# A change to a kernel

A Trainium2 kernel in Tile. Each change is traced through the code before it is run; then its result is given, and at the end why.

## The inputs

From the reference program:

~~~python
D_MODEL = 2048
BATCH = 1
SEQ = 256
DEPTH = 2
DEC_BATCH = 8
DEC_SEQ = 4
PAST_LEN = 2048
PAGE_SIZE = 128
N_MIX_LAYERS = (DEPTH + 1) // 2
N_SSM_LAYERS = DEPTH // 2
GLA_HEADS = 4
GLA_DK = D_MODEL // 16
GLA_DV = D_MODEL // 8
GLA_RANK = 16
GLA_LOGIT_NORM = 16.0
RET_HEADS = 4
RET_DK = D_MODEL // 16
RET_DV = D_MODEL // 8
GLA_KEY = GLA_HEADS * GLA_DK
GLA_VAL = GLA_HEADS * GLA_DV
RET_KEY = RET_HEADS * RET_DK
RET_VAL = RET_HEADS * RET_DV
D_MIX = GLA_VAL + RET_VAL
IN_COLS = 2 * GLA_KEY + 2 * GLA_VAL + GLA_RANK + 2 * RET_KEY + 2 * RET_VAL
CHUNK = 16
ROPE_BASE = 10000.0
S5_GROUP = 16
S5_GROUPS = D_MODEL // S5_GROUP
S5_STATE = 64
D_FF = 4 * D_MODEL
EPS = 1e-6
kernel_name = "hybrid_gla_retnet_s5_adaln_step"
~~~

The reference program's inputs, by name, type and shape:

~~~text
x_prompt: float32 [1, 256, 2048]
x_sample: float32 [8, 4, 2048]
state_gla: float32 [1, 8, 4, 128, 256]
state_ret: float32 [1, 8, 4, 128, 256]
state_s5_re: float32 [1, 8, 128, 64]
state_s5_im: float32 [1, 8, 128, 64]
c_prompt: float32 [1, 2048]
c_sample: float32 [8, 2048]
w_ada: float32 [2, 2, 2048, 6144]
b_ada: float32 [2, 2, 6144]
norm_pre: float32 [2, 2, 2048]
norm_post: float32 [2, 2, 2048]
w_in_mix: float32 [1, 2048, 6160]
w_gla_gk: float32 [1, 16, 512]
b_gla_gk: float32 [1, 512]
gla_head_norm: float32 [1, 4, 256]
ret_head_norm: float32 [1, 4, 256]
w_out_mix: float32 [1, 2048, 2048]
s5_lam_re: float32 [1, 128, 64]
s5_lam_im: float32 [1, 128, 64]
s5_log_dt: float32 [1, 128]
s5_b_re: float32 [1, 128, 64, 16]
s5_b_im: float32 [1, 128, 64, 16]
s5_c_re: float32 [1, 128, 16, 64]
s5_c_im: float32 [1, 128, 16, 64]
s5_d: float32 [1, 2048]
w_glu_a: float32 [1, 2048, 2048]
w_glu_b: float32 [1, 2048, 2048]
w_mlp_up: float32 [2, 2048, 8192]
w_mlp_down: float32 [2, 8192, 2048]
~~~

## The kernel

This version passes the check below. Parts that the changes do not touch are left out, as marked.

~~~python
import math
from contextlib import ExitStack
import numpy as np
import concourse.bass as bass
import concourse.tile as tile
from concourse import mybir
F32 = mybir.dt.float32
F32R = mybir.dt.float32r
I32 = mybir.dt.int32
AF = mybir.ActivationFunctionType
OP = mybir.AluOpType
AX = mybir.AxisListType
PSUM = bass.MemoryType.PSUM
D = 2048
NP = 256
NB, TS = 8, 4
NT = NP + NB * TS
# ... lines 18 to 32 left out
def _tables():
# ... lines 34 to 36 left out
    smp = col - NP
    for n, size in enumerate((256, 128, 64, 32, 16)):
        m = np.where(col < NP, col % size != 0, smp % TS != 0)
# ... lines 40 to 42 left out
    i = np.arange(NP)[None, :]
    caus = np.concatenate([i >= j, (i >= j + 128)[:, 128:]], axis=1)
# ... lines 45 to 51 left out
    for h in range(H):
# ... lines 53 to 57 left out
        dec = np.concatenate([i - j, (i - j - 128)[:, 128:]], axis=1)
# ... lines 59 to 64 left out
    pos = np.where(col < NP, col, PAST + smp % TS).astype(np.float32)
    ang = (pos[None, :] * inv[:, None]).astype(np.float64)
    cs, sn = np.cos(ang), np.sin(ang)
    for n, f in enumerate((1.0, DK ** -0.5)):
        t[C_ROT + n, :half, :NT] = cs * f
        t[C_ROT + n, half:, :NT] = cs * f
        t[C_ROT + n, :half, NT:] = sn * f
        t[C_ROT + n, half:, NT:] = -sn * f
    own = np.where(col < NP, 1, 2 + smp // TS)
# ... lines 74 to 84 left out
def _prep(a):
    a = {k: np.asarray(v) for k, v in a.items()}
    o = {}
    x = np.concatenate([a["x_prompt"].reshape(NP, D), a["x_sample"].reshape(NB * TS, D)], axis=0)
    o["xT"] = x.T.reshape(16, 128, NT).transpose(1, 0, 2)
    c = np.concatenate([a["c_prompt"], a["c_sample"]], axis=0)
# ... lines 91 to 94 left out
    o["g_in"] = _gran(np.concatenate([w[:, s:e] for s, e in cols], axis=1))
# ... lines 96 to 106 left out
    o["vec"] = np.concatenate([_feat(a["b_ada"]), _feat(a["norm_pre"]), _feat(a["norm_post"]), _feat(a["s5_d"]),
                               _feat(a["b_gla_gk"])], axis=1)
    hn = np.concatenate([a["gla_head_norm"][0], a["ret_head_norm"][0]], axis=0)
    o["hn"] = np.broadcast_to(hn.reshape(1, 4, 512), (128, 4, 512)).transpose(1, 0, 2)
    hs = np.zeros((128, 2, DV), np.float32)
    for k in range(2):
        hs[:, k] = np.repeat(hn[4 * k:4 * k + 4], 32, axis=0)
# ... lines 114 to 116 left out
    rep = np.repeat(a["s5_log_dt"][0][:, None], 64, axis=1)
    o["s5v"] = np.stack([v.reshape(NPAIR, 128).T for v in (rep, a["s5_lam_re"][0], a["s5_lam_im"][0])], axis=1)
    o["s5s"] = np.stack([a[k][0].reshape(NB, NPAIR, 128).transpose(2, 1, 0) for k in ("state_s5_re", "state_s5_im")],
                        axis=1)
    bn = np.zeros((2, 64, 4, 2, 16, 16), np.float32)
    cz = np.zeros((16, 4, 2, 64, 2, 2, 16), np.float32)
    for ri, (bk, ck) in enumerate((("s5_b_re", "s5_c_re"), ("s5_b_im", "s5_c_im"))):
# ... lines 124 to 130 left out
    o["idn"] = np.eye(128, dtype=np.float32)
# ... lines 132 to 138 left out
def build(tc, nc, d):
    mm = nc.tensor.matmul
    V, A, G = nc.vector, nc.scalar, nc.gpsimd
    E_ = mybir.EngineType
    es = ExitStack()
    const = es.enter_context(tc.tile_pool(name="const", bufs=1))
    rawp = es.enter_context(tc.tile_pool(name="raw", bufs=3))
    wp = es.enter_context(tc.tile_pool(name="w", bufs=4))
    c2p = es.enter_context(tc.tile_pool(name="c2", bufs=53))
    sp = es.enter_context(tc.tile_pool(name="small", bufs=3))
    mmp = es.enter_context(tc.tile_pool(name="mmp", bufs=2, space=PSUM))
# ... lines 150 to 158 left out
    def c2(name="c", dt=F32, shape=(128, 2, NT)):
        return c2p.tile(list(shape), dt, name=nm(name), tag="c2")
    def pair():
        return mmp.tile([128, 2, 512], F32, name=nm("mm"), tag="mm")
    def bank(shape=(128, 512)):
        return bp.tile(list(shape), F32, name=nm("b"), tag="b")
    cpad = ep.tile([128, 16, 50], F32, name="cpad")
    G.memset(cpad, 0.0)
# ... lines 167 to 171 left out
    idn = const.tile([128, 128], F32, name="idn")
    nc.sync.dma_start(idn, d["idn"])
# ... lines 174 to 178 left out
    def mod(n, l, s):
        if (n, l, s) not in mods:
            mods[n, l, s] = sp.tile([128, 16, 9], F32, name=nm(f"mod{n}"), tag=f"mod{n}", bufs=3 if n == "G" else 2)
        return mods[n, l, s]
    def load(src):
        raw = rawp.tile([128, 4, 512], F32, name=nm("raw"), tag="raw")
        nc.sync.dma_start(raw, src)
        return raw
    def split_w(raw, n=2, lo=(None, None)):
        out = []
        for hf in range(n):
            r = raw[:, 2 * hf:2 * hf + 2]
            wh = wp.tile([128, 2, 512], F32R, name=nm("wh"), tag="wh")
            A.copy(wh, r)
            wl = wp.tile([128, 2, 512], F32R, name=nm("wl"), tag="wl")
            (lo[hf] or V).tensor_sub(wl, r, wh.bitcast(F32))
            out.append((wh, wl))
        return out
    def split_a(t):
        hi = c2("hi", F32R)
        A.copy(hi, t)
        lo = c2("lo", F32R)
        V.tensor_sub(lo, t, hi.bitcast(F32))
        return hi, lo
    def gran_mm(ps, halves, pr, acts, first, last, part=None):
        nk = len(acts)
        for k4 in range(nk) if part is None else (2 * part, 2 * part + 1):
            n = halves[0][0].shape[1]
            wh, wl = halves[k4 // n]
            hi, lo = acts[k4]
            for c in range(2):
                cs = slice(128 * (2 * pr + c), 128 * (2 * pr + c) + 128)
                o = ps[:, c, :NT]
# ... lines 212 to 217 stand in the diff
        slot, kg = divmod(n, 4)
        for k4 in range(4):
            mm(ps[32 * k4:32 * k4 + 32, :], cpad[:, 4 * kg + k4, 18 - 9 * slot:50 - 9 * slot],
               raw[k4] if isinstance(raw, list) else raw[:, k4, :],
               start=n == 0, stop=n == 4 * len(blocks) - 1, tile_position=(0, 32 * k4))
    def ada_src(blocks, n):
        l, s, nb = blocks[n // 4]
        return d["g_ada"][l, s, nb, n % 4]
    def ada_end(ps, blocks):
        ev = c2("adae", shape=(128, 512))
        A.copy(ev, ps)
        yield
        pt = bank()
        for c in range(4):
            nc.tensor.transpose(pt[:, 128 * c:128 * c + 128], ev[:, 128 * c:128 * c + 128], idn)
        yield
        red = ep.tile([128, 4, 32], F32, name=nm("adar"), tag="adar", bufs=1)
        V.tensor_reduce(red, pt.rearrange("p (c j m) -> p c m j", c=4, j=4), axis=AX.X, op=OP.add)
        for slot, blk in enumerate(blocks):
            ada_out(blk, red[:, :, 9 * slot:9 * slot + 9])
        yield
    def ada_out(blk, v):
# ... lines 240 to 244 left out
        sl = slice(4 * eb, 4 * eb + 4)
# ... lines 246 to 250 left out
        if nb < 8:
            w = vec[:, V_PRE + g0:V_PRE + g0 + 4][:, :, None].to_broadcast([128, 4, 9])
            V.scalar_tensor_tensor(mod("A", l, s)[:, sl, :], t, 1.0, w, op0=OP.add, op1=OP.mult)
        else:
            w = vec[:, V_POST + g0:V_POST + g0 + 4][:, :, None].to_broadcast([128, 4, 9])
            V.tensor_mul(mod("G", l, s)[:, sl, :], t, w)
    def ada_group(blocks):
        ps = bank()
        for n in range(4 * len(blocks)):
            raw = load(ada_src(blocks, n))
            ada_mm(ps, blocks, n, raw)
            if n < 4 * len(blocks) - 1:
                yield
        for _ in ada_end(ps, blocks):
            pass
        yield 0
    def quarters(n):
        while True:
            if n > 0:
                yield [c2("adaw", shape=(128, 512)) for _ in range(4)]
            else:
                yield rawp.tile([128, 4, 512], F32, name=nm("raw"), tag="raw")
            n -= 1
    def ada_stream(groups, raws, depth=0, pre=2):
        cnt = [0]
        src = iter([ada_src(g, n) for g in groups for n in range(4 * len(g))])
        held = []
        def ahead():
            if depth and cnt[0] >= depth and held:
                return
            cnt[0] += 1
            s_ = next(src, None)
            if s_ is not None:
                raw = next(raws)
                if isinstance(raw, list):
                    for k4, t in enumerate(raw):
                        nc.sync.dma_start(t, s_[:, k4])
                else:
                    nc.sync.dma_start(raw, s_)
                held.append(raw)
        for _ in range(pre):
            ahead()
        yield 2
        tail = iter(())
        for k, g in enumerate(groups):
            ps = bank()
            for n in range(4 * len(g)):
                ada_mm(ps, g, n, held.pop(0))
                ahead()
                yield 1
                if next(tail, "end") == "end":
                    ended.add(k - 1)
            tail = ada_end(ps, g)
        for _ in tail:
            yield 0
        ended.add(len(groups) - 1)
    ended = set()
    def drain(gen, n=10 ** 9):
        for _ in range(n):
            if next(gen, "end") == "end":
                break
    def newton(r, v):
# ... lines 313 to 315 left out
        V.scalar_tensor_tensor(r, t, 1.5, r, op0=OP.add, op1=OP.mult)
    msq = sp.tile([128, NT], F32, name="msq", tag="msq", bufs=1)
    class Stat:
        def __init__(self, n_add=6):
            self.n, self.k, self.m = n_add, 0, 0
            self.acc = self.ps = self.due = None
        def total(self, t, end):
            self.ps = self.ps or bank((128, NT))
            for c in range(2):
                mm(self.ps, ones, t[:, c, :], start=self.m == 0 and c == 0, stop=end and c == 1)
            self.m += 1
        def add(self, t):
# ... lines 328 to 336 left out
            if self.k == 1:
                self.acc = sq
            else:
                V.tensor_add(self.acc, self.acc, sq)
            if self.k == self.n:
                self.put(self.acc)
# ... lines 343 to 356 left out
    def smp(t):
        return t[:, :, NP:].rearrange("p c (b t) -> p c b t", t=TS)
# ... lines 359 to 364 left out
    def h_mod(t, p, l, s, act=False):
        mA, mB = mod("A", l, s), mod("B", l, s)
        for c in range(2):
            ch = 2 * p + c
            if act and c <= act - 1:
                A.activation(t[:, c, :NP], t[:, c, :NP], AF.Identity, bias=mB[:, ch, 0:1], scale=mA[:, ch, 0:1])
            else:
                V.tensor_scalar(t[:, c, :NP], t[:, c, :NP], mA[:, ch, 0:1], mB[:, ch, 0:1], op0=OP.mult, op1=OP.add)
# ... lines 373 to 378 left out
    class Sub:
        def __init__(self, l, s, last=False, keep=1):
            self.keep = keep
            self.g = mod("G", l, s)
            self.st = Stat()
            self.y, self.last = {}, last
            self.ps, self.due = None, []
            self.n = 0
        def weights(self):
            self.sel = cst(C_SEL)
            self.w = [c2("gs", shape=(128, 16, 32)), c2("gx", shape=(128, 16, 32))]
            for w in self.w:
                G.memset(w, 0.0)
            G.memset(self.w[0][:, :, 0:1], 1.0)
            G.tensor_mul(self.w[0][:, :, 1:10], self.g, self.g)
            G.tensor_copy(self.w[1][:, :, 1:10], self.g)
        def add(self, p, t):
            if self.last:
                self.st.add(t)
# ... lines 398 to 403 left out
            G.tensor_mul(t[:, :, :NP], t[:, :, :NP], self.g[:, 2 * p:2 * p + 2, 0:1].to_broadcast([128, 2, NP]))
            G.tensor_mul(smp(t), smp(t), modc(self.g, p))
            self.y[p] = t
        def cross(self, keep=0):
            self.ps = self.ps or bank((128, NT))
            while len(self.due) > keep:
                p, *ts = self.due.pop(0)
                for k in range(2):
                    for c in range(2):
                        q = 2 * k + c
                        mm(self.ps[32 * q:32 * q + 32, :], self.w[k][:, 2 * p + c, :], ts[k][:, c, :], start=self.n == 0,
                           stop=self.n == 7, tile_position=(0, 32 * q))
                self.n += 1
        def finish(self, fill=None, prep=(None, None), hold=False, more=1):
            step = (lambda n=1: drain(fill, n)) if fill else (lambda n=1: None)
            with tc.manual_schedule(engines={E_.PE, E_.DVE, E_.Activation, E_.Pool}):
# ... lines 420 to 422 left out
                if not self.last:
                    self.cross()
                    part = c2("part", shape=(128, NT))
                    V.tensor_mul(part, self.ps, self.sel[:, :NT])
                    self.st.ps = bank((128, NT))
                    mm(self.st.ps, self.sel[:, NT:NT + 128], part, start=True, stop=True)
                    sums = pair()
                    mm(sums[:, 1, :NT], self.sel[:, NT + 128:NT + 256], part, start=True, stop=True)
                    mm(sums[:, 0, :NT], ones[64:], part[64:], start=True, stop=True, tile_position=(64, 0))
# ... lines 432 to 435 left out
                if self.last:
                    rp = bank((128, NT))
                    A.copy(rp, r1)
                    for n, p in enumerate((0, 1, 2, 3, 4, 5, 6, 7)):
                        t = self.y[p]
                        if n % 3 == 2 or n == 7:
                            z = pair()[:, :, :NT]
                            V.tensor_mul(z, t, bc2(rp))
                            V.tensor_add(x[p], x[p], z)
                        else:
                            V.tensor_mul(t, t, bc2(rp))
                            G.tensor_add(x[p], x[p], t)
# ... lines 448 to 452 left out
                V.scalar_tensor_tensor(a, sums[:, 0, :NT], 2.0, a, op0=OP.mult, op1=OP.add)
                V.tensor_mul(a, a, r1)
                V.scalar_tensor_tensor(msq, a, 1.0 / D, msq, op0=OP.mult, op1=OP.add)
# ... lines 456 to 462 left out
            def update(p):
                t = self.y.pop(p)
# ... lines 465 to 467 left out
    class Mlp:
        def __init__(self, l):
            self.l, self.hv, self.raw = l, {}, {}
            self.prep = (self.prep0, self.prep1)
        def w(self, kg):
            self.raw[kg] = load(d["g_up"][self.l, 0, kg])
        def split(self, kg):
            self.hv[kg] = split_w(self.raw.pop(kg))
        def split_far(self, kg):
            raw, out = self.raw.pop(kg), []
            for k in range(4):
                wh, wl = c2("wh", F32R, shape=(128, 1, 512)), c2("wl", F32R, shape=(128, 1, 512))
                A.copy(wh, raw[:, k:k + 1])
                V.tensor_sub(wl, raw[:, k:k + 1], wh.bitcast(F32))
                out.append((wh, wl))
            self.hv[kg] = out
        def before(self, n, far=7):
# ... lines 485 to 493 left out
        def prep0(self):
            raw = self.raw[1]
            self.hv[1] = []
            for hf in range(2):
                wh = wp.tile([128, 2, 512], F32R, name=nm("wh"), tag="wh")
                A.copy(wh, raw[:, 2 * hf:2 * hf + 2])
                self.hv[1].append((wh, wp.tile([128, 2, 512], F32R, name=nm("wl"), tag="wl")))
        def prep1(self, hf=0):
            wh, wl = self.hv[1][hf]
            V.tensor_sub(wl, self.raw[1][:, 2 * hf:2 * hf + 2], wh.bitcast(F32))
            if hf:
                del self.raw[1]
        def head(self, r, update, fill):
            l, acts, hs, his, ps = self.l, [], {}, {}, [None, None]
            def ahead(k):
# ... lines 509 to 511 left out
                if 0 <= k - 1 < 8:
                    lo = c2("lo", F32R)
                    V.tensor_sub(lo, hs.pop(k - 1), his[k - 1].bitcast(F32))
                    acts.extend(chunks([(his.pop(k - 1), lo)]))
                if k < 8:
                    h_mod(hs[k], k, l, 1, act=2)
                    his[k] = c2("hi", F32R)
                    A.copy(his[k], hs[k])
            with tc.manual_schedule(engines={E_.PE, E_.DVE, E_.Activation, E_.Pool}):
                for kg in range(4):
                    for k in ((0, 1, 2), (3, 4), (5, 6), (7, 8))[kg]:
                        ahead(k)
                        if k == 0:
                            self.prep1(1)
                    for pr in range(2):
                        if kg == 0:
                            ps[pr] = pair()
                        gran_mm(ps[pr], self.hv[kg], pr, acts[4 * kg:4 * kg + 4], kg == 0, kg == 3)
                    drain(fill, 1)
            self.hv.clear()
            return acts, ps
# ... lines 533 to 539 stand in the diff
            due = [0.0]
            def fill_in(rate):
                due[0] += rate
                while due[0] > 0:
                    due[0] -= next(fill, None) or 1
            def w_load(i):
                if i < len(slots):
                    k, u, n = slots[i]
# ... lines 548 to 554 stand in the diff
                    t = c2("relu")
# ... lines 556 to 561 stand in the diff
                w_load(1)
                w_split(0)
                hidden(0, ps)
                for i, (k, u, n) in enumerate(slots):
                    w_load(i + 2)
                    if i == len(slots) - 6 and not last:
                        sub.weights()
                    w_split(i + 1)
                    if k == "up":
                        for pr in range(2):
                            if n == 0:
                                ps[pr] = pair()
                            gran_mm(ps[pr], hv[i], pr, acts[4 * n:4 * n + 4], n == 0, n == 3)
                            fill_in(0.28 if side else 0.3)
                        if n == 3:
                            hidden(u, ps)
                        if side:
                            drain(side, 1)
# ... lines 580 to 592 stand in the diff
            if after:
                drain(after, 1)
            return sub.finish(after, prep, hold, more)
    x = []
    xsaves = [None, tc.dram_tile([128, 16, NT], F32, name="xsave")]
    def x_load(src, p):
        t = c2("x")
        nc.sync.dma_start(t, src[:, 2 * p:2 * p + 2, :])
        return t
    st = Stat(7)
    first = ada_group([(0, 0, 0), (0, 0, 4)])
    for n in range(8):
        if n < 4:
            x += [x_load(d["xT"], p) for p in (2 * n, 2 * n + 1)]
        if 2 <= n < 6:
            for p in (2 * n - 4, 2 * n - 3):
                st.add(x[p])
        if n == 6:
            r = st.rstd(keep=True)
        drain(first, 1)
    drain(first)
    def kgran_(hv, acts, acc, u, first, done=None):
        for pr in range(2):
            ps = pair()
            gran_mm(ps, hv, pr, acts, True, True)
            yield
            pi = 2 * u + pr
            if first:
                acc[pi] = c2("acc")
                A.copy(acc[pi], ps[:, :, :NT])
            else:
                V.tensor_add(acc[pi], acc[pi], ps[:, :, :NT])
            if done:
                done(pi, acc[pi])
            yield
# ... lines 628 to 630 left out
    def ada_raws():
        while True:
            yield rawp.tile([128, 4, 512], F32, name=nm("raw"), tag="raw")
            yield ap.tile([128, 4, 512], F32, name=nm("raw"), tag="raw2", bufs=1)
    groups = [[(0, 0, kb), (0, 0, 4 + kb)] for kb in (1, 2, 3)] + [[(0, 0, 8), (0, 0, 9)], [(0, 0, 10), (0, 0, 11)]]
    groups += [[(0, 1, 0), (0, 1, 4), (0, 1, 1)], [(0, 1, 5), (0, 1, 2), (0, 1, 6)], [(0, 1, 3), (0, 1, 7)]]
    cond = ada_stream(groups, ada_raws())
# ... lines 638 to 640 left out
    def projected(pi, t):
        full.add(pi)
        if GG <= pi < GG + 4 or pi >= RG:
            A.activation(t, t, AF.Silu)
    at = c2
# ... lines 646 to 651 left out
    def blocks(t, size):
        return t[:, :, :NP].rearrange("p c (n two s) -> p c n two s", two=2, s=size)
    def gla_log(hp, wgk):
        lt = at("l")
        for c in range(2):
            lg = bank((128, NT))
            h = 2 * hp + c
            mm(lg, wgk[:, 128 * h:128 * h + 128], glr, start=True, stop=True)
# ... lines 660 to 662 left out
        A.activation(g, g, AF.Exp, scale=-1.0)
        A.activation(g, g, AF.Ln, bias=ones[:, 0:1])
        V.scalar_tensor_tensor(g, lt, 0.0, g, op0=OP.min, op1=OP.subtract)
        return g
    def gla_smp(gs):
# ... lines 668 to 682 left out
        for hp in range(2):
            hs = slice(2 * hp, 2 * hp + 2)
            V.tensor_mul(t[:, 0, hs], t[:, 0, hs], proj[GQ + hp][:, :, NP:])
            for n in (1, 2):
                V.tensor_mul(t[:, n, hs], t[:, n, hs], proj[GK + hp][:, :, NP:])
        return t, dec
    def gla_elem(hp, g, o):
# ... lines 690 to 692 left out
        def cum(n):
# ... lines 694 to 697 left out
            V.tensor_tensor_scan(flat(t), mask.pop(n), flat(g), 0.0, op0=OP.mult, op1=OP.add)
            return t
        yield 1.5
        P_ = slice(0, NP)
        t = cum(4)
        qa = at("qa", shape=(128, 2, NP))
        A.activation(qa, t[:, :, P_], AF.Exp, scale=1.0 / 16)
        V.tensor_mul(qa, qa, q[:, :, P_])
        ka = at("ka", shape=(128, 2, NP))
        A.activation(ka, t[:, :, P_], AF.Exp, scale=-1.0 / 16)
        V.tensor_mul(ka, ka, k[:, :, P_])
        kb = at("kb", shape=(128, 2, NP))
# ... lines 710 to 712 left out
        A.activation(kb, kb, AF.Exp, scale=1.0 / 16)
# ... lines 714 to 716 left out
        for n, size in ((1, 128), (2, 64), (3, 32)):
            t = cum(n)
            tb = blocks(t, size)
            nb = NP // (2 * size)
            ev = tb[:, :, :, 0]
            V.tensor_sub(ev, tb[:, :, :, 0, size - 1:size].to_broadcast([128, 2, nb, size]), ev)
            A.activation(t[:, :, :NP], t[:, :, :NP], AF.Exp, scale=1.0 / 16)
# ... lines 724 to 728 left out
        tp = t[:, :, :NP]
        V.tensor_sub(tp, t[:, :, NP - 1:NP].to_broadcast([128, 2, NP]), tp)
        A.activation(tp, tp, AF.Exp, scale=1.0 / 16)
        V.tensor_mul(tp, tp, k[:, :, :NP])
        o["ke"] = t
        yield 1.5
    def ret_elem(hp, o):
        for n, key, src in ((0, "q", proj[RQ + hp]), (1, "k", proj[RK + hp])):
            rot = cst(C_ROT + n)
            yield
            cs = rot[:, :NT]
# ... lines 740 to 743 left out
            V.tensor_mul(r_, src, bc2(cs))
            V.tensor_add(r_, r_, t)
            o[key] = r_
    def gla_att(h, o):
        c = h % 2
        ps = bank((128, 384))
# ... lines 750 to 752 left out
        def blk(k_, q_, j0, m, i0, n):
            p0, off = loc(j0)
            mm(ps[p0:p0 + m, i0 + off:i0 + off + n], k_[:, c, j0:j0 + m], q_[:, c, i0:i0 + n],
               start=True, stop=True, tile_position=(0, p0))
# ... lines 757 to 767 left out
    def ret_att(h, o):
        c = h % 2
        ps = bank((128, 384))
        mm(ps[:, :256], o["k"][:, c, 0:128], o["q"][:, c, 0:256], start=True, stop=True)
        mm(ps[:, 256:], o["k"][:, c, 128:256], o["q"][:, c, 128:256], start=True, stop=True)
        t = at("att", shape=(128, 384))
        V.tensor_mul(t, ps, o["dm"].pop(h))
        return t
    def rstd_small(ss, n, scale):
        v = ap.tile([128, n], F32, name=nm("sv"), tag="sv", bufs=2)
        V.tensor_scalar(v, ss, scale, EPS, op0=OP.mult, op1=OP.add)
# ... lines 779 to 784 left out
        V.tensor_scalar(s_, s_, -0.5, 1.5, op0=OP.mult, op1=OP.add)
        V.tensor_mul(r_, r_, s_)
        return r_
    def head_norm(kind, o_ps, out, gains):
        n = len(o_ps)
        if kind == 0:
            ss = ap.tile([128, n], F32, name=nm("hs"), tag="hs", bufs=2)
            for i, o_ in enumerate(o_ps):
                A.activation(out[i], o_, AF.Square, accum_out=ss[:, i:i + 1])
            r_ = rstd_small(ss, n, 1.0 / DV)
            for i, o_ in enumerate(o_ps):
# ... lines 796 to 798 left out
        for i, o_ in enumerate(o_ps):
# ... lines 800 to 803 left out
        for i, o_ in enumerate(o_ps):
# ... lines 805 to 809 left out
    def samples(kind, qs, ks, kos, dec):
# ... lines 811 to 814 left out
        ps = bank((32, 512))
        for h in range(4):
            nc.tensor.transpose(ps[:, 128 * h:128 * h + 128], kos(h // 2)[:, h % 2], idn)
# ... lines 818 to 820 left out
        else:
            for h in range(4):
                hs = slice(128 * h, 128 * h + 128)
# ... lines 824 to 829 left out
        ps = bank((32, 128))
# ... lines 831 to 879 left out
        for gb in range(4):
# ... lines 881 to 885 left out
            for h in range(4):
# ... lines 887 to 898 left out
                G.dma_start(dst[gb][:, h], st[h])
# ... lines 900 to 904 left out
        for h in range(4):
            mm(os_[32 * h:32 * h + 32, :], ats[:, 32 * h:32 * h + 32],
               vst[h // 2].bitcast(F32)[0:64, 256 * (h % 2):256 * (h % 2) + 256], start=False, stop=True,
               tile_position=(0, 32 * h))
        gn = ap.tile([128, DV], F32, name=nm("gns"), tag="gns", bufs=1)
        nc.sync.dma_start(gn, d["hns"][:, kind, :])
        on = ap.tile([128, DV], F32, name=nm("ons"), tag="ons", bufs=1)
        head_norm(kind, [os_], [on], gn)
        yield 3
        pt = bank((128, 2, 128))
        for c in range(2):
            nc.tensor.transpose(pt[:, c, :], on[:, 128 * c:128 * c + 128], idn)
        for h in range(4):
            t = proj[gates[kind] + h][:, :, NP:]
            V.tensor_mul(t, pt[:, :, 32 * h:32 * h + 32], t)
        ready.add(kind)
        yield
    def head(kind, h, o, gn):
# ... lines 923 to 925 left out
        pv = bank((128, 2, DV))
        for jb in range(2):
            for dv in range(2):
                nc.tensor.transpose(pv[:, jb, 128 * dv:128 * dv + 128], v[:, dv, 128 * jb:128 * jb + 128], idn)
        vt = at("vt", shape=(128, 2, DV))
        A.copy(vt, pv)
        yield 2
        pk = bank((128, 2, 128))
        ke = o["ke"] if kind == 0 else o["k"]
        for jb in range(2):
            nc.tensor.transpose(pk[:, jb, :], ke[:, h % 2, 128 * jb:128 * jb + 128], idn)
        kt = ap.tile([128, 2, 128], F32, name=nm("ket"), tag="ket", bufs=2)
        if kind == 0:
            A.copy(kt, pk)
# ... lines 940 to 942 left out
        po = bank((128, 2, DV))
        mm(po[:, 0, :], att[:, 0:128], vt[:, 0, :], start=True, stop=True)
        mm(po[:, 1, :], att[:, 128:256], vt[:, 0, :], start=True, stop=False)
        mm(po[:, 1, :], att[:, 256:384], vt[:, 1, :], start=False, stop=True)
        on = at("on", shape=(128, 2, DV))
        head_norm(kind, [po[:, 0, :], po[:, 1, :]], [on[:, 0, :], on[:, 1, :]], gn)
        yield 2
        pf = bank((128, DV))
        for jb in range(2):
            mm(pf, kt[:, jb, :], vt[:, jb, :], start=jb == 0, stop=jb == 1)
        sf = at("sf", shape=(128, DV))
        A.copy(sf, pf)
        G.dma_start(d["o_glap" if kind == 0 else "o_retp"][h], sf)
        pt = bank((128, 2, NP))
        for ib in range(2):
            for c in range(2):
                nc.tensor.transpose(pt[:, c, 128 * ib:128 * ib + 128], on[:, ib, 128 * c:128 * c + 128], idn)
        V.tensor_mul(mrg[:, :, :NP], pt, mrg[:, :, :NP])
# ... lines 961 to 966 left out
    def gla_start():
        wgk = at("wgk", shape=(128, 512))
        nc.sync.dma_start(wgk, d["w_gk4"])
        for _ in range(8):
# ... lines 971 to 973 left out
        yield from need(GK, 4)
        gla["t"], gla["dec"] = gla_smp(gla["g"])
        yield
    def gla_samples():
        t = gla["t"]
        f = [lambda hp, n=n: t[:, n, 2 * hp:2 * hp + 2] for n in range(3)]
        yield from samples(0, f[0], f[1], f[2], gla["dec"])
    def gla_heads():
        for hp in range(2):
# ... lines 983 to 985 left out
            yield from gla_elem(hp, gla["g"][hp], o)
            yield from need(GV + 2 * hp, 2)
            yield from need(GG + 2 * hp, 2)
            for c in range(2):
                yield from head(0, 2 * hp + c, o, gn[:, c, :])
    els = [{}, {}]
    def ret_start():
        yield from need(RQ, 4)
        for hp in range(2):
            yield from ret_elem(hp, els[hp])
        yield
    def ret_samples():
        f = [lambda hp, n=n: els[hp][n][:, :, NP:] for n in "qk"]
        yield from samples(1, f[0], f[1], f[1], None)
    def ret_heads():
        for hp in range(2):
            yield from need(RV + 2 * hp, 2)
            yield from need(RG + 2 * hp, 2)
# ... lines 1004 to 1007 left out
            for c in range(2):
                yield from head(1, 2 * hp + c, els[hp], gn[:, c, :])
    slots = [("g_in", u, kb, 1, 1, kb == 0, 0) for kb in range(2) for u in range(8)]
# ... lines 1011 to 1014 left out
    raws, hvs = {}, {}
    def w_load(i):
        if i < len(slots):
            k, u, kb = slots[i][:3]
            raws[i] = load(d[k][u, kb])
    def w_split(i):
        if i < len(slots):
            hvs[i] = split_w(raws.pop(i), 2, (None, G))
# ... lines 1023 to 1031 left out
    def low_rank(kb):
        gp = bank((128, NT))
        for pp in range(2):
            t = hts.pop(2 * kb + pp)
            for c in range(2):
                j = 2 * pp + c
                mm(gp[32 * j:32 * j + 32, :], wglr[:, 4 * kb + j, :], t[:, c, :], start=True, stop=True,
                   tile_position=(0, 32 * j))
# ... lines 1040 to 1052 left out
    def step(g, n=1):
        for _ in range(n):
            next(g, None)
    def need(first, n):
        while not all(pi in full for pi in range(first, first + n)):
            yield
    def attention():
        yield from gla_start()
        yield from gla_heads()
        busy.append(0)
        yield from gla_samples()
        busy.clear()
        yield from ret_start()
        yield from ret_heads()
        busy.append(1)
        yield from ret_samples()
        busy.clear()
    sub = Sub(0, 0)
    yacc, late, oacts, ps = {}, [], {}, [None, None]
    att = attention()
    m = Mlp(0)
    with tc.manual_schedule(engines={mybir.EngineType.PE, mybir.EngineType.SP}):
# ... lines 1075 to 1079 left out
        for i, (k, u, kb, start, stop, init, fin) in enumerate(slots):
            inp = k == "g_in"
            w_load(i + 2)
            if i == OUT + 6:
                sub.weights()
# ... lines 1085 to 1093 left out
            if i + 1 in (OUT, OUT + 8):
                for nkb in ((0, 1) if i + 1 == OUT else (2, 3)):
                    while 2 * nkb + 1 not in mixed or nkb // 2 not in ready:
                        step(att)
                    oacts[nkb] = chunks([split_a(mixed.pop(2 * nkb + n)) for n in range(2)])
            hv = hvs.pop(i)
            acts = chunks(hops[kb]) if inp else oacts[kb]
            acc = proj if inp else yacc
            for pr in range(2):
                pi = 2 * u + pr
                if start:
                    ps[pr] = pair()
                gran_mm(ps[pr], hv, pr, acts, start, stop, 0)
                fill_in(i)
                gran_mm(ps[pr], hv, pr, acts, start, stop, 1)
                if stop:
                    o_ = ps[pr][:, :, :NT]
                    if init:
                        acc[pi] = c2("acc")
                        A.copy(acc[pi], o_)
                    else:
                        V.tensor_add(acc[pi], acc[pi], o_)
                    if fin and inp:
                        projected(pi, acc[pi])
                    elif fin:
                        late.append(pi)
                fill_in(i)
            if i in (6, 14, 15):
                n = {6: 1, 14: 2, 15: 3}[i]
                while n - 1 not in ended:
                    next(cond)
                make_block(n)
            while len(late) > 2:
                pi = late.pop(0)
                sub.add(pi, yacc[pi])
        while late:
            pi = late.pop(0)
            sub.add(pi, yacc[pi])
# ... lines 1132 to 1138 stand in the diff
    MAGIC = 1.5 * 2.0 ** 23
    s5n = {}
    for n in ("mag4", "l4r", "l4i", "nl4i"):
        s5n[n] = const.tile([128, NPAIR], F32, name=f"s5{n}")
    s5end = const.tile([128, 2, NPAIR], F32, name="s5end")
    s5w = const.tile([128, 2, NPAIR], F32, name="s5w")
    s5tab = tc.dram_tile([16, 128, 2, 256], F32, name="s5tab")
    s5b = tc.dram_tile([16, 128, 4, 2, 128], F32, name="s5b")
    s5c = tc.dram_tile([8, 4, 128, 512], F32, name="s5c")
    s5k = tc.dram_tile([16, 128, 4, 32], F32, name="s5k")
    pes = ExitStack()
    pp_ = pes.enter_context(tc.tile_pool(name="s5pre", bufs=1, side="right"))
    def s5_pre():
        cnt = [0]
        def t64(dt=F32):
            cnt[0] += 1
            return pp_.tile([128, NPAIR], dt, name=nm("t64"), tag=f"t64{cnt[0]}")
        def ts(o, i, a, b=None, op0=OP.mult, op1=OP.add):
            V.tensor_scalar(o, i, a, b, op0=op0, op1=op1) if b is not None else V.tensor_scalar(o, i, a, None, op0=op0)
        def stt(o, i, a, j, op0=OP.mult, op1=OP.add):
            V.scalar_tensor_tensor(o, i, a, j, op0=op0, op1=op1)
        def exp_(o, v, w, wi):
# ... lines 1161 to 1168 left out
            for k in (720, 120, 24, 6, 2, 1):
                stt(o, o, 1.0 / k, r_, OP.add, OP.mult)
            ts(o, o, 1.0, op0=OP.add)
            ts(n, n, 127.0, op0=OP.add)
# ... lines 1173 to 1190 left out
        hi = 6.28125
        md = float(np.int32(np.float32(TWO_PI - hi).view(np.int32) & -4096).view(np.float32))
        stt(r_, n, -hi, a)
        stt(r_, n, -md, r_)
        stt(r_, n, -(TWO_PI - hi - md), r_)
        ts(r_, r_, 0.5)
        r2, sn, cs = t64(), t64(), t64()
# ... lines 1198 to 1201 left out
        for k, sg in ((11, -1), (9, 1), (7, -1), (5, 1), (3, -1)):
            stt(sn, sn, sg / f_(k), r2, OP.add, OP.mult)
        stt(sn, sn, 1.0, r_, OP.add, OP.mult)
        ts(cs, r2, 1.0 / f_(16), -1.0 / f_(14))
        stt(cs, cs, 1.0, r2, OP.mult, OP.mult)
        for k, sg in ((12, 1), (10, -1), (8, 1), (6, -1), (4, 1), (2, -1)):
            stt(cs, cs, sg / f_(k), r2, OP.add, OP.mult)
        ts(cs, cs, 1.0, op0=OP.add)
# ... lines 1210 to 1224 left out
        unit(cs, sn)
        double(E[:, 0, 0], E[:, 0, 1], cs, sn)
# ... lines 1227 to 1230 left out
        lam = [[t64() for _ in range(3)] for _ in range(3)]
# ... lines 1232 to 1235 left out
        for m_, m, k in ((0, mag, 0), (1, mag2, 1), (3, s5n["mag4"], 2)):
            V.tensor_mul(lam[m_][0], m, E[:, k, 0])
            V.tensor_mul(lam[m_][1], m, E[:, k, 1])
# ... lines 1239 to 1252 left out
        f = [{n: t64() for n in ("fr", "nfr", "nfi")} for _ in range(4)]
        for o, op in (("fr", OP.add), ("nfi", OP.subtract)):
# ... lines 1255 to 1261 left out
        for m_ in range(1, 4):
            a_, b_ = f[m_ - 1], f[m_]
# ... lines 1264 to 1270 left out
        for _ in range(4):
            yield
        def turned(g, m_, ri, z):
            pt = bank()
            for ch in range(4):
                nc.tensor.transpose(pt[:, 128 * ch:128 * ch + 128], z[:, 4 * ch:4 * ch + 4], idn)
            t = c2("ft", shape=(128, 4, 128))
            A.copy(t.rearrange("p c n -> p (c n)"), pt)
            row = 32 * (3 - m_)
# ... lines 1280 to 1284 left out
        def lags(g, m_, zs, cts):
            pt = bank((128, 4, 32))
            for n, ct in enumerate(cts):
                for k in range(8):
                    ch, q = 2 * n + k // 4, k % 4
                    for ri in range(2):
                        mm(pt[32 * q:32 * q + 32, ch, :], zs[ri][:, 4 * ch + q].rearrange("p k i -> p (k i)"),
                           ct[:, k, ri, :], start=ri == 0, stop=ri == 1, tile_position=(0, 32 * q))
            t = pp_.tile([128, 4, 32], F32, name=nm("lag"), tag="lag", bufs=2)
            if m_ == 0:
                dd = pp_.tile([128, 4, 32], F32, name=nm("dd"), tag="dd", bufs=1)
# ... lines 1296 to 1298 left out
            else:
                A.copy(t, pt)
            G.dma_start(s5k[4 * g:4 * g + 4, :, m_].rearrange("c p n -> p c n"), t)
        late = []
        sel32 = pp_.tile([128, 32], F32, name="sel32")
        V.tensor_reduce(sel32, idn.rearrange("p (q m) -> p m q", q=4), axis=AX.X, op=OP.add)
        saves = []
        def later(n):
            while saves:
                saves.pop(0)()
            while len(late) > n:
                late.pop(0)()
        for g in range(4):
# ... lines 1312 to 1318 left out
            for m_ in range(4):
                def fb(n):
                    return f[m_][n][:, 16 * g:16 * g + 16][:, :, None].to_broadcast([128, 16, 16])
                zs = []
                for ri, (na, nb) in enumerate((("fr", "nfi"), ("nfi", "nfr"))):
# ... lines 1324 to 1327 left out
                    G.memset(z, 0.0)
                    for k in range(2):
                        ks = slice(64 * k, 64 * k + 64)
# ... lines 1331 to 1333 left out
                    late.append(lambda a=(g, m_, ri, z): turned(*a))
                    if ri:
                        late.append(lambda a=(g, m_, list(zs), list(cts)): lags(*a))
# ... lines 1337 to 1341 left out
        for p in range(8):
            ct = c2("ct", shape=(128, 8, 2, 32))
            nc.sync.dma_start(ct, d["cz"][p])
            for t_ in range(4):
# ... lines 1346 to 1352 left out
                G.dma_start(s5c[p, t_], o.rearrange("p q r i -> p (q r i)"))
                yield
        parts = []
        for k0_ in (5, 2):
            cs_ = [c2(n_, shape=(128, NPAIR, 8)) for n_ in ("tc", "ts")]
            m1, m2 = c2("m1", shape=(128, NPAIR, 4)), c2("m2", shape=(128, NPAIR, 4))
            G.memset(cs_[0][:, :, 0:1], 1.0)
            G.memset(cs_[1][:, :, 0:1], 0.0)
            for k in range(3):
                n = 1 << k
                lo, hi_ = slice(0, n), slice(n, 2 * n)
                def eb(ri):
                    return E[:, k + k0_, ri][:, :, None].to_broadcast([128, NPAIR, n])
                for o, i0, i1, op in ((cs_[0], cs_[0], cs_[1], OP.subtract), (cs_[1], cs_[1], cs_[0], OP.add)):
                    V.tensor_mul(m1[:, :, lo], i0[:, :, lo], eb(0))
                    V.tensor_mul(m2[:, :, lo], i1[:, :, lo], eb(1))
                    V.tensor_tensor(o[:, :, hi_], m1[:, :, lo], m2[:, :, lo], op=op)
                yield
            parts.append(cs_)
        for g in range(8):
# ... lines 1373 to 1376 left out
            m_ = c2("m1", shape=(128, 8, 8, 8))
# ... lines 1378 to 1406 left out
    r, update = m.run(r, update, fill, side=s5_pre(), after=fill1, prep=(s5_first, None), hold=True, more=3)
# ... lines 1408 to 1411 left out
    hf, h4, vps, xs, cls, lgs, zs, s5st = ({} for _ in range(8))
# ... lines 1413 to 1416 left out
    def s5_h(p):
# ... lines 1418 to 1423 left out
        for c in range(2):
# ... lines 1425 to 1427 left out
            else:
                V.tensor_scalar(o, o, mA[:, ch, 0:1], mB[:, ch, 0:1], op0=OP.mult, op1=OP.add)
# ... lines 1430 to 1433 left out
        for q in range(4):
            for s_ in range(TS):
# ... lines 1436 to 1438 left out
                else:
                    A.copy(o, i)
        nc.sync.dma_start(xsaves[1][:, 2 * p:2 * p + 2, :], x[p])
    def s5_in(ch):
        p, c = ch // 2, ch % 2
        rb = rbs.pop(ch)
        vps[ch] = [bank((128, 4, 72)) for _ in range(2)]
        for ri in range(2):
            for q in range(4):
                mm(vps[ch][ri][:, q, :], rb[q // 2][:, q % 2, ri, :], h4[p][:, q, c, :], start=True, stop=True)
        if c:
            del h4[p]
    def s5_state(ch):
# ... lines 1452 to 1454 left out
        sl = slice(4 * ch, 4 * ch + 4)
        cf = c2("cf", shape=(128, 2, 4, 64))
        G.memset(cf[:, :, :, 0:1], 0.0)
        A.copy(cf[:, :, :, 1:], s5n["mag4"][:, sl][:, None, :, None].to_broadcast([128, 2, 4, 63]))
        x_ = c2("xs", shape=(128, 2, 4, 72))
        s0 = s0s[p][:, :, 4 * c:4 * c + 4]
        G.memset(x_[:, :, :, 0:1], 0.0)
        A.copy(x_[:, 0, :, 64:], s0[:, 0])
# ... lines 1463 to 1466 left out
        for ri in range(2):
            G.tensor_mul(u[:, 0, ri], x_[:, ri, :, 64:], lam("l4r"))
            G.tensor_mul(u[:, 1, ri], x_[:, 1 - ri, :, 64:], lam("nl4i" if ri else "l4i"))
        G.tensor_add(u[:, 0], u[:, 0], u[:, 1])
        s5st[ch] = cf, x_, u
    def s5_scan(ch):
        p, c = ch // 2, ch % 2
        v = vps.pop(ch)
        tb = tabs.pop(ch)
        sl = slice(4 * ch, 4 * ch + 4)
        t4 = [tb[:, k].rearrange("p (q n) -> p q n", q=4) for k in range(2)]
        a, b = (c2(n_, shape=(128, 2, 4, 64)) for n_ in "mb")
        cf, x_, u = s5st.pop(ch)
# ... lines 1480 to 1485 left out
        G.dma_start(d["o_s5s"][:, :, sl], so)
# ... lines 1487 to 1490 left out
        V.tensor_tensor_scan(fl(b), fl(cf), fl(a), 0.0, op0=OP.mult, op1=OP.add)
        A.copy(s5w[:, :, sl], b[:, :, :, 63])
# ... lines 1493 to 1498 left out
    def s5_out(ch):
        p, c = ch // 2, ch % 2
        yb = bank((128, TS, 72))
        yf = yb.rearrange("p s k -> p (s k)")
        qs = [slice(32 * q, 32 * q + 32) for q in range(4)]
        o = xs.pop(ch)
        lag = lgs[p]
        for m_ in range(4):
            for q, w in enumerate(qs):
                mm(yf[w, 72 * m_:], lag[w, c, m_, :], hf[p][w, c, :TS - m_].rearrange("p s k -> p (s k)"),
                   start=m_ == 0, stop=False, tile_position=(32 * q, 32 * q))
        for t_ in range(TS):
            for ri in range(2):
                for q, w in enumerate(qs):
                    mm(yb[w, t_, :], cls[p][t_][:, 4 * c + q, ri, :], o[:, ri, q, :], start=False,
                       stop=t_ == TS - 1 and ri == 1, tile_position=(0, 32 * q))
# ... lines 1515 to 1517 left out
        if c:
            del hf[p], cls[p], lgs[p]
            zact[p] = split_a(zs.pop(p))
    def s5_sload(p):
# ... lines 1522 to 1524 left out
        cls[p] = [c2("cl", shape=(128, 8, 2, 32)) for _ in range(4)]
        for t_ in range(4):
            nc.sync.dma_start(cls[p][t_].rearrange("p q r i -> p (q r i)"), s5c[p, t_])
    sub = Sub(1, 0, keep=2)
    accs = ({}, {})
    def glu_done(which):
        def f(pi, t):
            if which:
                A.activation(t, t, AF.Sigmoid)
                V.tensor_mul(accs[0][pi], accs[0][pi], t)
                del accs[1][pi]
# ... lines 1536 to 1538 left out
    for b, size in enumerate(S5B):
# ... lines 1540 to 1542 left out
    ops, hvs = {}, {}
    def glu_load(i):
# ... lines 1545 to 1547 left out
        raws[i] = raw = rawp.tile([128, 4, 512], F32, name=nm("raw"), tag="raw")
        for k in range(nk):
            nc.sync.dma_start(raw[:, 2 * k:2 * k + 2], d["g_glu"][w_, u, k0_ + k])
    def glu_split(i):
        if i < len(glu):
            hvs[i] = split_w(raws.pop(i), glu[i][-1], (None, None))
    def glu_steps(gi):
        b, w_, u, k0_, nk = glu[gi]
        if b not in ops:
            ops.clear()
            ops[b] = chunks([zact.pop(k0_ + k) for k in range(nk)])
        glu_load(gi + 2)
        if gi == len(glu) - 10:
            sub.weights()
# ... lines 1562 to 1566 left out
        g = kgran_(hvs.pop(gi), ops[b], accs[w_], u, b == 0, glu_done(w_) if b == len(S5B) - 1 else None)
        for _ in range(2):
# ... lines 1569 to 1571 left out
    def s5_slot(s):
        def glu_run():
            for gi in range(NG * (s - G0), NG * (s - G0) + NG):
                if 0 <= gi < len(glu):
                    yield from glu_steps(gi)
# ... lines 1577 to 1606 left out
        for _ in g:
            pass
    raws = {}
    late = []
    m = Mlp(1)
    def add_late(keep):
        while len(late) > keep:
            pi = late.pop(0)
            sub.add(pi, accs[0][pi])
    def s5_last():
        e = c2("e", shape=(128, 4, NPAIR))
        e = [e[:, n] for n in range(4)]
        out = c2("s5o", shape=(128, 2, NPAIR))
        V.tensor_mul(e[0], s5w[:, 0], s5end[:, 0])
        V.tensor_mul(e[1], s5w[:, 1], s5end[:, 1])
        V.tensor_add(out[:, 0], e[0], e[1])
        V.tensor_mul(e[1], s5w[:, 0], s5end[:, 1])
        V.tensor_mul(e[2], s5w[:, 1], s5end[:, 0])
        V.tensor_sub(out[:, 1], e[1], e[2])
        G.dma_start(d["o_s5p"], out)
    with tc.manual_schedule(engines={E_.PE, E_.SP}):
        s5_state(0)
        s5_h(0)
        s5_state(1)
        s5_h(1)
        s5_load(1)
        for s in range(G0 + len(glu) // NG):
            s5_slot(s)
            if s == 18:
                s5_last()
# ... lines 1637 to 1643 stand in the diff
    ees.close()
    es.close()
def kernel(**inputs):
    import concourse.bacc as _bacc
    import concourse.tile as _tile
    from concourse.bass_utils import run_bass_kernel_spmd as _run
    arrays = _prep(inputs)
    nc = _bacc.Bacc("TRN2", target_bir_lowering=False, num_devices=1)
    d = {}
    for name, a in arrays.items():
        d[name] = nc.dram_tensor(name, a.shape, mybir.dt.from_np(a.dtype), kind="ExternalInput").ap()
    for name, shape in _OUTS.items():
        d[name] = nc.dram_tensor(name, shape, F32, kind="ExternalOutput").ap()
    with _tile.TileContext(nc) as tc:
        build(tc, nc, d)
    r = _run(nc, [arrays], core_ids=[0])
    o = {k: np.asarray(r.results[0][k]) for k in _OUTS}
    xo = o["o_x"].transpose(2, 1, 0).reshape(NT, D)
# ... lines 1662 to 1667 left out
    return (np.ascontiguousarray(xo[:NP].reshape(1, NP, D)), np.ascontiguousarray(xo[NP:].reshape(NB, TS, D)),
# ... lines 1669 to 1671 left out
~~~

## The check

Each version is built for the chip and then run in the instruction-level simulator with its race detector on. The run must end, and the outputs must be finite and agree with the reference within bounds. A version can fail by a data race, a semaphore race, a deadlock, NaN or inf, wrong values, a read of memory that it has not written, or a refusal by the build. The simulator fills memory that was never written with NaN and refuses most reads of bytes that still belong to an earlier tile. Tile gives a tile its slot at its first write; tiles of one tag take their slots in the order in which the code first writes them, while other ready work may be reordered; a deadlock over slots is found when the kernel is built.

## Change 1, to the kernel above

~~~diff
--- before.py
+++ after.py
@@ -212,6 +212,19 @@
                 mm(o, wh[:, k4 % n, cs], hi, start=first and k4 == 0, stop=False)
                 mm(o, wh[:, k4 % n, cs], lo, start=False, stop=False)
                 mm(o, wl[:, k4 % n, cs], hi, start=False, stop=last and k4 == nk - 1)
+    def tok_mm(ps, pq, halves, acts, raw, smps):
+        n = halves[0][0].shape[1]
+        for b in range(2):
+            o, cs = ps[:, b, :], slice(128 * b, 128 * b + 128)
+            for k, (hi, lo) in enumerate(acts):
+                wh, wl = (halves[k // n][m_][:, k % n] for m_ in range(2))
+                mm(o, hi[:, cs], wh, start=k == 0, stop=False)
+                mm(o, hi[:, cs], wl, start=False, stop=False)
+                mm(o, lo[:, cs], wh, start=False, stop=k == 3)
+            if b == 0:
+                yield
+        for k in range(4):
+            mm(pq[32 * k:32 * k + 32, :], smps[:, k], raw[:, k], start=True, stop=True, tile_position=(0, 32 * k))
     def chunks(pairs):
         return [(hi[:, c, :], lo[:, c, :]) for hi, lo in pairs for c in range(2)]
     def ada_mm(ps, blocks, n, raw):
@@ -533,7 +546,7 @@
         def run(self, r, update, fill, last=False, side=None, after=None, prep=(None, None), hold=False, more=1):
             l = self.l
             sub = Sub(l, 1, last)
-            hid, acc, hv = {}, {}, {}
+            hid, acc, hv, smps, raws = {}, {}, {}, {}, {}
             slots = []
             for u in range(1, 17):
                 slots += [("up", u, n) for n in range(4) if u < 16] + [("dn", u - 1, n) for n in range(4)]
@@ -548,7 +561,9 @@
                     self.raw[i] = load(d["g_up"][l, u, n] if k == "up" else d["g_dn"][l, n, u])
             def w_split(i):
                 if i < len(slots):
-                    hv[i] = split_w(self.raw.pop(i))
+                    raw = self.raw.pop(i)
+                    hv[i] = split_w(raw)
+                    raws[i] = raw if last else None
             def hidden(u, ps):
                 hid[u] = []
                 for pr in range(2):
@@ -556,6 +571,38 @@
                     A.activation(t, ps[pr][:, :, :NT], AF.Relu)
                     V.tensor_mul(t, t, t)
                     hid[u].append(split_a(t))
+                    if not last:
+                        continue
+                    if pr == 0:
+                        smps[u] = c2("smps", shape=(128, 4, 32))
+                    G.tensor_copy(smps[u][:, 2 * pr:2 * pr + 2], t[:, :, NP:])
+            tok = {}
+            sel = last and c2("sel", shape=(128, 32))
+            if last:
+                V.tensor_reduce(sel, idn.rearrange("p (q m) -> p m q", q=4), axis=AX.X, op=OP.add)
+            def down(hv_, ops_, n, first, raw, smp_):
+                ps_, pq = pair(), bank()
+                yield from tok_mm(ps_, pq, hv_, ops_, raw, smp_)
+                yield
+                if first:
+                    tok[n] = [c2("tok", shape=(128, 512)) for _ in range(3)]
+                for t, o in zip(tok[n], (ps_[:, 0], ps_[:, 1], pq)):
+                    if first:
+                        A.copy(t, o)
+                    else:
+                        V.tensor_add(t, t, o)
+                yield
+            def turn(n):
+                ts_ = tok.pop(n)
+                for pr in range(2):
+                    o = pair()
+                    for c in range(2):
+                        fs = slice(128 * (2 * pr + c), 128 * (2 * pr + c) + 128)
+                        for b in range(2):
+                            nc.tensor.transpose(o[:, c, 128 * b:128 * b + 128], ts_[b][:, fs], idn)
+                        mm(o[:, c, NP:NT], ts_[2][:, fs], sel, start=True, stop=True)
+                    acc[2 * n + pr] = c2("acc")
+                    A.copy(acc[2 * n + pr], o[:, :, :NT])
             acts, ps = self.head(r, update, fill)
             with tc.manual_schedule(engines={E_.PE, E_.SP}):
                 w_load(0)
@@ -580,13 +627,20 @@
                     else:
                         if n == 0:
                             ops = chunks(hid.pop(u))
-                        g = kgran_(hv[i], ops, acc, n, u == 0, sub.add if u == 15 else None)
+                        if u < 15 and last:
+                            g = down(hv[i], ops, n, u == 0, raws[i], smps[u])
+                        else:
+                            g = kgran_(hv[i], ops, acc, n, u == 0, sub.add if u == 15 else None)
+                        if u == 14 and n and last:
+                            turn(n - 1)
+                        if u == 15 and n == 0 and last:
+                            turn(3)
                         for _ in range(2):
                             drain(g, 2)
                             fill_in(0.28 if side else 0.3)
                         if side and n < 3:
                             drain(side, 1)
-                    del hv[i]
+                    del hv[i], raws[i]
                 drain(fill)
             if side:
                 drain(side)
@@ -1132,7 +1186,7 @@
         drain(cond)
     aes.close()
     _b = [(0, 1, 8 + n) for n in range(4)] + [(1, 0, 4 * k + n) for n in range(4) for k in range(2)]
-    fill = ada_stream([_b[n:n + 3] for n in range(0, 12, 3)], quarters(3), 3, 3)
+    fill = ada_stream([_b[n:n + 3] for n in range(0, 12, 3)], quarters(48), 48, 3)
     drain(fill, 1)
     r, update = sub.finish(fill, m.prep, more=3)
     TWO_PI = 2 * math.pi
@@ -1637,7 +1691,7 @@
     add_late(0)
     drain(fill1)
     ses.close()
-    fill = ada_stream([[(1, 1, 8), (1, 1, 9)], [(1, 1, 10), (1, 1, 11)]], quarters(3), 3, 3)
+    fill = ada_stream([[(1, 1, 8), (1, 1, 9)], [(1, 1, 10), (1, 1, 11)]], quarters(48), 48, 3)
     drain(fill, 1)
     r, update = sub.finish(fill, m.prep, more=3)
     m.run(r, update, fill, last=True)
~~~

### Trace

**Step 1. The hunks in order.**
- `tok_mm` is new: `hi`/`lo` slices stationary, `wh`/`wl` moving, output in two PSUM banks of `ps`, plus a sample product from `raw` and `smps` into `pq`, one quadrant per `k`.
- `run`: new dicts `smps`, `raws`.
- `w_split`: keeps the `raw` tile (tag "raw", 3 slots) when `last`.
- `hidden`: when `last`, a Pool copy into a c2 tile `smps[u]`.
- `sel`, `down`, `turn`: c2 tiles `sel`, twelve `tok`, later `acc`; PSUM from `pair` and `bank`.
- Slot loop: chooses `down` for u < 15 when `last`, calls `turn`, deletes `raws[i]`.
- First fill: `quarters(3), 3, 3` becomes `quarters(48), 48, 3`, which concerns tag "c2", 53 slots.
- Last fill: the same replacement.

**Step 2. Are the `tok_mm` shapes right?** `halves` holds two (wh, wl) pairs of [128,2,512], so n = 2 and `halves[k // n][m_][:, k % n]` is [128,512] for k = 0..3. `hi[:, cs]` is [128,128]. The output is 128 tokens × 512 features in one bank, within the 512-column limit. `start` is at k = 0 and `stop` at the third product of k = 3. For samples, `smps[:, k]` is [128,32] and lands on `pq[32k:32k+32]` with `tile_position=(0, 32 * k)`. By the Trainium skill's PSUM page, `first_mm` clears the bank only in the quadrants written, so the four starts do not disturb one another.

**Step 3. Is `turn` correct?** `ts_[2][:, fs]` has partitions (k, sample), and `sel` sums the four groups: its reduction over q of the identity gives 1 where p mod 32 = m. The output is feature × 32, into columns 256..287 of the bank holding the two transposes. Its start clears bits, not data, and the transposes need no later accumulation. Values agree.

**Step 4. Does `turn` see finished tokens?** `down` stops at b = 0, after `tok_mm`, after the evacuation, then ends: four nexts, and `drain(g, 2)` runs twice. At u = 14, n = 1, `turn(0)` follows a complete `down` for n = 0; `turn(3)` is called at u = 15, n = 0, before `kgran_` adds into `acc[0]`. `kgran_` with u = 15 finds all eight `acc`. Closed.

**Step 5. Does keeping `raw` starve the three raw slots?** At trip i, `w_load(i + 2)` asks for the slot of raw i−1, whose last matmul was written in trip i−1 on PE. Live are i, i+1, i+2: exactly three. With `quarters(48)` and 16 quarters the fill's `n > 0` branch always returns c2 tiles. This ring closes, and the cost moves to c2.

**Step 6. What does the new first fill hold?** Before, `if depth and cnt[0] >= depth and held: return` with depth 3 let the first three quarters drain, after which `quarters` gave raw tiles. Twelve c2 slots were occupied only early. Now `cnt[0] >= 48` is not met until the source ends, so each `held.pop(0)` is followed by `ahead()`, and three quarters × four c2 tiles = 12 slots stay held. The groups are four of three blocks: 48 quarters. `head` drains 4, `finish` an unprinted number, and the slots consume 2 × 0.28 = 0.56 each, so the fill lasts for dozens of the 124 slots.

**Step 7. How many c2 tiles live in the first `run`?**
- `x`: 8. The printed save to `xsaves[1]` is in `s5_h`, after this run, and `xsaves[0]` is None.
- `acts`: `head` appends one `hi` and one `lo` for each of eight k: 16.
- `acc`: 8 from the dn slots 4..7 (u = 0).
- Quarters: 12.

That is 44. Slots 8..11 are up 2, and `hid[1]` (two pairs) adds 4: 48. At slot 11 `hidden(2)` writes, in order, `relu`, `hi`, `lo`, then the second `relu`, `hi`, `lo`. The first `relu` can go after its split, so reaching the second `relu` takes 48 + 4 = 52, and completing it 53.

**Step 8. Does the side work need c2 too?** Yes: `side=s5_pre()` is passed to this run and advanced once per up slot and on three of four dn slots. Its printed lines take `ct` tiles, `z` tiles queued in `late` for `turned`, and `t = c2("ft", shape=(128, 4, 128))`; later it holds `parts`, with four `tc`/`ts` tiles, and `m1`, `m2`. Some allocations (1312–1341) are left out, but `zs` keeps a pair per `m_` and `list(cts)` is held for `lags`. Two `z` and the `ct` tiles exceed the one slot left. `ada_end` adds an `adae` tile. Before the change the same base was 40 or 41, leaving about twelve.

**Step 9. Could a late slot simply make the writers wait?** The tiles of one tag are first written in code order. `relu` in `hidden` must get a slot before it reads `ps`, and `pair()` has only two slots, both held by up u. The next dn slot's `pair()` needs one of them, and PE is in `manual_schedule`, so PE stops there. The matmuls that would release `hid[u-1]` and the quarters (`ada_mm` in a later `fill_in`) stand behind that point. The same holds for a side transpose waiting for its `z`. A cycle over slots follows.

**Step 10. The last run.** `tok` takes 12 in place of `acc` 8, with `smps` 2, `sel` 1, `x` 8, `acts` 16, `hid` 8, `relu` 1: 48, plus up to 12 quarters while the fill of 16 runs. That can exceed 53 around u = 2 as well, depending on how many quarters the unprinted part of `finish` consumes. This is a second, weaker danger of the same kind.

**Step 11. Weighing.** The arithmetic and PSUM use of the token-major path hold. The permanent twelve quarter tiles in the first run bring the c2 demand to 53 before the side work's tiles, with the PE order and the two `mm` slots closing the cycle. The forecast is a slot deadlock found at build; the remaining doubt is the side's unprinted tile lifetimes.

Verdict before the run: it deadlocks (chance of passing: 14 in 100).

### Result

The version deadlocked.

~~~text
DeadlockException: Deadlock detected!
Tile mm1259_7823 (needed by I-7824, InstMatmult from kernel.py::212) is waiting for a slot of tag 'mm' of pool 'mmp' (bufs=2); all of that tag's slots are held by mm1203_7452, mm1204_7477.
Tile dd1510_9646 (needed by I-9647, InstTensorTensor from kernel.py::1350) is waiting for a slot of tag 'dd' of pool 's5pre' (bufs=1); all of that tag's slots are held by dd1383_8732.
Tile fz1237_7684 (needed by I-7685, InstMemset from kernel.py::1382) is waiting for a slot of tag 'c2' of pool 'c2' (bufs=53); all of that tag's slots are held by acc1160_7197, acc1162_7224, acc1169_7261, acc1175_7300, acc1182_7337, acc1184_7364, acc1191_7401, acc1197_7440, adae1227_7653, adaw1192_7407, adaw1193_7408, adaw1194_7409, adaw1195_7410, adaw1206_7507, adaw1207_7508, adaw1208_7509, adaw1209_7510, adaw1228_7659, adaw1229_7660, adaw1230_7661, adaw1231_7662, bt1210_7517, ct1211_7519, ct1212_7521, fb1236_7681, hi1027_6279, hi1030_6292, hi1033_6304, hi1042_6378, hi1045_6390, hi1052_6462,  [cut]
Tile wh1273_7915 (needed by I-7916, InstTensorCopy from kernel.py::192) is waiting for a slot of tag 'wh' of pool 'w' (bufs=4); all of that tag's slots are held by wh1239_7690, wh1241_7694, wh1255_7815, wh1257_7819.
If the tiles on a line above must be live at the same time, raise bufs= for their tag or give some of them another tag.
  line 1711, in kernel: with _tile.TileContext(nc) as tc:
~~~

## Trying a fix

Steps 6 to 9 found it. The cut c2 line (53 slots) lists twelve adaw tiles, eight acc and one adae, while fz1237 waits; mm1259 waits behind mm1203 and mm1204. The first `quarters(48), 48, 3` is the fault. Step 10's count puts the last fill's same depth at risk.

~~~diff
--- before.py
+++ after.py
@@ -1187,5 +1187,5 @@
     aes.close()
     _b = [(0, 1, 8 + n) for n in range(4)] + [(1, 0, 4 * k + n) for n in range(4) for k in range(2)]
-    fill = ada_stream([_b[n:n + 3] for n in range(0, 12, 3)], quarters(48), 48, 3)
+    fill = ada_stream([_b[n:n + 3] for n in range(0, 12, 3)], quarters(3), 3, 3)
     drain(fill, 1)
     r, update = sub.finish(fill, m.prep, more=3)
@@ -1692,5 +1692,5 @@
     drain(fill1)
     ses.close()
-    fill = ada_stream([[(1, 1, 8), (1, 1, 9)], [(1, 1, 10), (1, 1, 11)]], quarters(48), 48, 3)
+    fill = ada_stream([[(1, 1, 8), (1, 1, 9)], [(1, 1, 10), (1, 1, 11)]], quarters(48), 3, 3)
     drain(fill, 1)
     r, update = sub.finish(fill, m.prep, more=3)
~~~

The first run returns to its passing fill and keeps no `raw`. The last fill stays off tag raw, and past its first three quarters holds one, four c2 tiles. At `hidden(2)` that makes 48 + 4, so 52 of 53. The next quarter waits only for matmuls already ahead on PE. The tight count, left-out lines and the token path are the remaining risks. Chance of passing: 79 in 100.

The patched version passed the check.

The pass confirms that the longer hold of the first fill caused the deadlock; the patched version was not run on a chip. The patch cures it. No shown run tested the last fill's hunk alone, and it gives up prefetch depth there. "waits only for matmuls already ahead on PE" is too strong: `c2` slots are also freed by work on other engines, such as the `relu` readers. The 48 + 4 count was not measured.

## Why change 1 failed

Tiles of one tag are first written in code order, by the check's statement. A side tile without a `c2` slot therefore blocks the later `relu` of `hidden`, which must read `ps` before PE can go on. Before the change, `quarters(3), 3, 3` moved the stream to `raw` tiles after three quarters, so its 12 `c2` slots came back before the side work needed them.

On a chip. The build stops while the instructions are being ordered, so no program exists and nothing reaches a chip.

The trace in hindsight. Steps 6 to 9 decided the case.

Step 11's "bring the c2 demand to 53 before the side work's tiles" holds only as a count that leaves the side work out; in order of time it misleads. That 53 counts `relu` and `hidden(2)` tiles written after the blocked `fz` tile. Before the side tiles the count is 48.

Step 7's "48 + 4 = 52" is false: with the first `relu` gone, as the step itself says, `hi`, `lo` and the second `relu` make 51; its 53 holds. Step 8's "the one slot left" and its 40 rest on that 52 and are false too: above the 48, five slots were left for `adae` and the side tiles. The other recounted numbers hold: 124 slots, 48 quarters, 44, 16.

Step 8 rested partly on left-out lines; the result settles that doubt. Step 10's second danger stayed a possibility: the message shows only the first run, and the patched version lowers the last fill's depth, so its pass neither proves nor refutes that danger.

To carry over. When a change lets a prefetch stream keep its tiles in a shared tag for its whole length, add its steady holding to every other live tile of that tag at the trip where side work also allocates, and check whether the next request in code order blocks the one that frees PSUM.
